# A change to a kernel

A Trainium2 kernel in raw Bass. Each change is traced through the code before it is run; then its result is given, and at the end why.

## The inputs

From the reference program:

~~~python
D_MODEL = 1024
BATCH = 1
SEQ = 512
DEPTH = 1
GRID_W = 64
Q_BLOCK = 128
ROPE_THETA = 10000.0
EPS = 1e-6
H_A = 8
QK_NOPE = 64
QK_ROPE = 32
V_DIM_A = 64
Q_LORA = 256
KV_LORA = 128
H_B = 8
KV_B = 2
HD_B = 64
D_FF = 4 * D_MODEL
PLE_DIM = 256
IN_SPLITS = [Q_LORA, KV_LORA + QK_ROPE, H_B * HD_B, KV_B * HD_B, KV_B * HD_B, D_MODEL, D_MODEL]
D_IN = sum(IN_SPLITS)
DEPTH_2 = 2
N_A_LAYERS = DEPTH_2 // 2
N_B_LAYERS = DEPTH_2 - N_A_LAYERS
GDN_HEADS = 8
GDN_DK = 128
GDN_DV = 128
GDN_QK_WIDTH = GDN_HEADS * GDN_DK
GDN_V_WIDTH = GDN_HEADS * GDN_DV
GDN_CONV = 4
GDN_CHUNK = 64
GDN_IN_WIDTH = 2 * GDN_QK_WIDTH + 2 * GDN_V_WIDTH + 2 * GDN_HEADS
FOX_HEADS = 16
FOX_HD = 64
FOX_WIDTH = FOX_HEADS * FOX_HD
FOX_QBLOCK = 128
KV_WIDTH = 2 * FOX_WIDTH + FOX_HEADS
D_FF_2 = int(math.ceil(8 * D_MODEL / 3 / 256) * 256)
RMS_EPS = 1e-6
_drawn_inputs = setup_inputs
def setup_inputs(seed=0):
    out = dict(first_inputs(seed))
    for name, value in second_inputs(seed + 1).items():
        if name != "x":
            out[name + "_2"] = value
    return out
def setup_inputs(seed=0):
    import zlib
    import numpy as np
    out = dict(_drawn_inputs(seed))
    spreads = {}
    factors = {'g_mix': 4.895, 'g_qa': 8.0, 'g_kva': 5.612, 'g_qn': 8.0, 'g_kn': 8.0, 'g_ple': 25.83}
    for name, (base, spread) in spreads.items():
        noise = np.random.default_rng([zlib.crc32(name.encode()), seed]).standard_normal(out[name].shape)
        drawn = base * np.exp(spread * noise) if base else spread * noise
        out[name] = __import__('jax').numpy.asarray(drawn.astype(out[name].dtype))
    for name, factor in factors.items():
        out[name] = (out[name] * factor).astype(out[name].dtype)
    return out
~~~

## The kernel

This version passes the check below. Parts that the changes do not touch are left out, as marked.

~~~python
import math
import numpy as np
P = 128
T = 512
TT = T // P
D = 1024
DT = D // P
EPS = 1e-6
GRID_W = 64
ROPE_THETA = 10000.0
HEADS = 8
NOPE, ROPE, DV_A = 64, 32, 64
# ... lines 13 to 42 left out
N_CONV = CONV_TAPS * 3 * GH
CONST_AT = {}
_col = 0
for _name, _n in [("identity", P), ("heads_of_pair", 2), ("ones", 1), ("causal_bias", P),
# ... lines 47 to 51 left out
def shape_constants():
    c = np.zeros((P, N_CONST), np.float32)
    def put(name, value):
        at, n = CONST_AT[name]
        c[:, at:at + n] = value
    row, col = np.arange(P)[:, None], np.arange(P)[None, :]
    put("identity", row == col)
# ... lines 59 to 81 left out
class Chunk:
    def __init__(self, first, i=0, per_turn=0):
        assert per_turn % 2 == 0
        self.slot = first % 2
        self.number = first + i * per_turn if per_turn else first
        self.uses = first // 2 + 1 + i * (per_turn // 2) if per_turn else first // 2 + 1
        self.first, self.i, self.per_turn = first, i, per_turn
# ... lines 89 to 92 left out
        self.place, self.at = place, at
# ... lines 94 to 117 left out
class Weights:
# ... lines 119 to 160 left out
        at = names.index(name)
# ... lines 162 to 165 left out
    def split_high(self, act, chunk):
        if chunk.first >= self.total:
            return
        width = self.width[chunk.first]
        act.wait_ge(self.loaded[chunk.slot], 16 * chunk.uses)
        if chunk.first in self.apart:
            act.wait_ge(self.products, self.apart[chunk.first][2])
        elif chunk.first >= 2:
            act.wait_ge(self.products, self.tiles_at(chunk, -1))
        self.nc.scalar.copy(self.high_of(chunk.first)[:, 0:width],
                            self.raw[:, chunk.slot, 0:width]).then_inc(self.high_ready, 1)
    def tiles_at(self, chunk, by=0):
        at = self.tiles_before[chunk.first + by]
# ... lines 179 to 192 left out
    def split_low_vector(self, dve, n):
        if n >= self.total:
            return
        width = self.width[n]
        dve.wait_ge(self.high_ready, n + 1)
        self.nc.vector.tensor_tensor(out=self.low_of(n)[:, 0:width],
                                     in0=self.raw[:, n % 2, 0:width],
                                     in1=self.high_of(n)[:, 0:width].bitcast(self.f32),
                                     op=self.sub).then_inc(self.low_ready, 1)
    def split_low_all(self, pool, name):
        first = self.start[name] + 1
        for turns, items in dict(self.plan)[name]:
# ... lines 205 to 220 left out
    def cols(matrix, kt, n, at, tiles=2):
# ... lines 222 to 302 left out
def build_program(nc, w, plan, constants, tables, out):
# ... lines 304 to 311 left out
    def place(name, at, shape, dtype=mybir.dt.float32):
        under = int(at * 256)
        if under == 0:
            with nc.sbuf_tensor(name, shape, dtype) as tensor:
                return tensor
        with nc.sbuf_tensor(name + "_under", [P, under], mybir.dt.float32), nc.sbuf_tensor(name, shape, dtype) as tensor:
            return tensor
    def stage(label, at=None):
        return Stage(nc, label, place, at)
    with ctx:
        weights = Weights(nc, enter, plan, w["weights"])
        const = enter(nc.sbuf_tensor("const", [P, N_SMALL_CONST], f32))
        gains = enter(nc.sbuf_tensor("gains", [P, N_GAINS], f32))
        conv = enter(nc.sbuf_tensor("conv", [P, N_CONV], f32))
        x = enter(nc.sbuf_tensor("x_stream", [P, DT, T], f32))
        square_sum = enter(nc.sbuf_tensor("square_sum", [P, T], f32))
        psum = enter(nc.psum_tensor("psum", [P, 8, T], f32))
# ... lines 329 to 331 left out
        identity, ones = constant("identity"), constant("ones")
# ... lines 333 to 335 left out
        def product(bank, w_parts, a_parts, first, last):
            (wh, wl), (ah, al) = w_parts, a_parts
            nc.tensor.matmul(bank, wh, ah, start=first, stop=False)
            nc.tensor.matmul(bank, wh, al, start=False, stop=False)
            return nc.tensor.matmul(bank, wl, ah, start=False, stop=last)
        def product_by_parts(pe, k, banks, w_parts, x_parts, high_done, low_done):
            (wh, wl), (xh, xl) = w_parts, x_parts
            columns = [(bank, slice(m * P, (m + 1) * P)) for m, bank in enumerate(banks)]
            pe.wait_ge(high_done, k + 1)
            for bank, sl in columns:
                nc.tensor.matmul(psum[:, bank, :], wh[:, k, sl], xh, start=k == 0, stop=False)
                nc.tensor.matmul(psum[:, bank, :], wl[:, k, sl], xh, start=False, stop=False)
            pe.wait_ge(low_done, k + 1)
            for bank, sl in columns:
                last = nc.tensor.matmul(psum[:, bank, :], wh[:, k, sl], xl, start=False, stop=k == DT - 1)
# ... lines 351 to 358 left out
        def front(gates, split, q_a, k_a, v_a, qk_b, v_b):
# ... lines 360 to 379 left out
            with stage("front", 152) as s:
                entry = NextEntry(s, "mixer", lambda t: gain("g_mix", t), split, factor, 6, 7, squares)
                latent_stat, head_stat = s.sbuf("latent_stat", [P, 3, 2 * TT], f32), s.sbuf("head_stat", [P, 3, 6 * TT * 2], f32)
# ... lines 383 to 399 left out
                with nc.Block() as block:
                    @block.sync
                    def _(sp):
# ... lines 403 to 409 left out
                        sp.dma_start(conv[:], w["conv"]).then_inc(conv_in, 16)
# ... lines 411 to 414 left out
                    def _(pe):
# ... lines 416 to 429 left out
                                    last = nc.tensor.matmul(psum[:, 6, at:at + 1], source[:, j * P:(j + 1) * P], ones, start=True, stop=True)
                            last.then_inc(latent_summed, 1)
                        def latent_spreads():
                            pe.wait_ge(latent_inverted, 1)
# ... lines 434 to 441 stand in the diff
                            for j in range(TT):
                                at = 16 + (n * TT + j) * 2
                                last = nc.tensor.matmul(psum[:, 6, at:at + 2], squares[:, n % 2, j * P:(j + 1) * P],
                                                        constant("heads_of_pair"), start=True, stop=True)
                            last.then_inc(head_summed, 1)
                        def spread_heads(n):
# ... lines 448 to 452 left out
                            for j in range(TT):
                                at = (n * TT + j) * 2
                                for half in range(2):
                                    last = nc.tensor.matmul(psum[half * HD_B:(half + 1) * HD_B, 6 + n % 2, j * P:(j + 1) * P],
                                                            head_stat[:, 2, at + half:at + half + 1].broadcast_to([P, HD_B]),
                                                            identity, start=True, stop=True)
# ... lines 459 to 467 left out
                        whole_tile(c0 + 1, 0, 2, split)
# ... lines 469 to 475 left out
                        for m in range(4, 9):
                            if m % 2 == 0:
                                chunk_ready(c0 + m // 2)
                            whole_tile(c0 + m // 2, m % 2, free(m), split)
# ... lines 480 to 485 left out
                        whole_tile(c0 + 4, 1, free(9), split)
# ... lines 487 to 491 left out
                        for n in range(Q_TILES):
                            bank = free(first_q + n)
                            for k in range(2):
                                last = product(psum[:, bank, :], [y[:, k, n * P:(n + 1) * P] for y in parts],
# ... lines 496 to 498 left out
                        for j in range(TT):
                            last = nc.tensor.transpose(psum[:, 7, j * P:(j + 1) * P], values[:, j * P:(j + 1) * P], identity)
# ... lines 501 to 513 left out
                        for g in range(n_gates):
                            if g % 2 == 0:
                                chunk_ready(gate_chunk + g // 2)
                            whole_tile(gate_chunk + g // 2, g % 2, free(first_gate + g), split)
# ... lines 518 to 520 left out
                    def _(act):
# ... lines 522 to 539 left out
                        nc.scalar.activation(latent_stat[:, 1, :], latent_stat[:, 0, :], ACT.Sqrt).then_inc(latent_root, 1)
# ... lines 541 to 587 left out
                    def _(dve):
# ... lines 589 to 591 left out
                        def low(c):
                            weights.split_low_vector(dve, c)
# ... lines 594 to 630 left out
                        for tile, size in ((0, Q_LORA), (1, KV_LORA)):
                            at = slice(TT * tile, TT * (tile + 1))
                            nc.vector.tensor_scalar(latent_stat[:, 0, at], psum[:, 6, TT * (1 + tile):TT * (2 + tile)], 1.0 / size, EPS,
                                                    ALU.mult, ALU.add).then_inc(latent_mean, 1)
                        dve.wait_ge(latent_root, 1)
                        nc.vector.reciprocal(latent_stat[:, 2, :], latent_stat[:, 1, :]).then_inc(latent_inverted, 1)
# ... lines 637 to 659 left out
                        for n in range(Q_TILES):
                            bank = (first_q + n) % 4
                            dve.wait_ge(weights.products, first_q + n + 1)
                            if n < n_q:
                                for side, rows in enumerate((lower, upper)):
                                    last = nc.vector.tensor_scalar(q_a[0:NOPE, 2 * n + side, :], psum[rows, bank, :], DQ_A ** -0.5, None,
                                                                   ALU.mult)
                            else:
                                last = nc.vector.tensor_copy(q_rope[:, n - n_q, :], psum[:, bank, :])
# ... lines 669 to 698 left out
        def attention(label, pairs, out_split, forget=False, prob=None, decayed=None, at=None):
# ... lines 700 to 702 left out
            with stage(label, at) as s:
# ... lines 704 to 722 left out
                with nc.Block() as block:
                    @block.tensor
                    def _(pe):
# ... lines 726 to 742 left out
                        def turn(u):
# ... lines 744 to 746 left out
                            for kt in range(blocks(u)):
                                last = nc.tensor.transpose(psum[:, 4 + u % 2, kt * P:(kt + 1) * P],
                                                           prob_tiles[:, u % 6, kt * P:(kt + 1) * P], identity)
# ... lines 750 to 818 left out
                    def _(act):
                        if forget:
                            nc.scalar.copy(identity_16[:], identity).then_inc(bias_ready, 1)
# ... lines 822 to 888 left out
        def whole_tile(chunk, m, bank, split):
            high, low = weights.parts(Chunk(chunk), DT)
            sl = slice(m * P, (m + 1) * P)
            for k in range(DT):
                last = product(psum[:, bank, :], (high[:, k, sl], low[:, k, sl]),
                               (split[:, 0, k, :], split[:, 1, k, :]), k == 0, k == DT - 1)
            last.then_inc(weights.products, 1)
        class NextEntry:
            def __init__(self, s, prefix, gain_at, split, factor, sum_bank, spread_bank, squares=None, root=True):
                self.gain_at, self.split, self.factor, self.squares, self.root_taken = gain_at, split, factor, squares, root
                self.sum_bank, self.spread_bank = sum_bank, spread_bank
# ... lines 900 to 905 left out
            def high(self, act, k):
                nc.scalar.activation(self.split[:, 0, k, :], x[:, k, :], ACT.Copy, scale=self.gain_at(k)).then_inc(self.high_done, 1)
# ... lines 908 to 947 left out
                for j in range(TT):
                    last = nc.tensor.matmul(psum[:, self.sum_bank, j:j + 1], square_sum[:, j * P:(j + 1) * P], ones,
                                            start=True, stop=True)
                last.then_inc(self.summed, 1)
# ... lines 952 to 959 stand in the diff
                nc.scalar.activation(self.stat[:, 1, :], self.stat[:, 0, :], ACT.Sqrt).then_inc(self.rooted, 1)
            def copy_factor(self, act):
                act.wait_ge(self.spread, 1)
                nc.scalar.copy(self.factor[:], psum[:, self.spread_bank, :]).then_inc(self.factor_ready, 1)
# ... lines 964 to 973 left out
        class Merge:
# ... lines 975 to 995 left out
            def scalar(self, act):
                weights.split_high(act, Chunk(self.start + 1))
                for i in range(2):
                    weights.split_high(act, Chunk(self.start + 2 * i + 2))
                    for m in range(4):
                        act.wait_ge(self.summed, 4 * i + m + 1)
                        nc.scalar.activation(self.merged[:, 0, 4 * i + m, :], self.part[:, 0, m, :], ACT.Copy,
                                             scale=0.5).then_inc(self.high_ready, 1)
                    weights.split_high(act, Chunk(self.start + 2 * i + 3))
            def vector(self, dve):
# ... lines 1006 to 1017 left out
                weights.split_low_vector(dve, self.start + 1)
                for i in range(2):
                    for m in range(4):
                        gate(i, 0, m)
                    weights.split_low_vector(dve, self.start + 2 * i + 2)
# ... lines 1023 to 1030 left out
                    weights.split_low_vector(dve, self.start + 2 * i + 3)
        class MixerOut:
# ... lines 1033 to 1037 left out
            def tensor(self, pe):
# ... lines 1039 to 1045 left out
                for t in range(2, DT):
# ... lines 1047 to 1050 left out
                    whole_tile(start + t // 2, t % 2, t % 4, merged)
# ... lines 1052 to 1058 left out
            def vector(self, dve):
# ... lines 1060 to 1062 left out
                for t in range(DT):
# ... lines 1064 to 1069 left out
                    if t % 2:
                        weights.split_low_vector(dve, self.start + t // 2 + 2)
        class Mlp:
# ... lines 1073 to 1085 left out
            def bank_of(self, half, i):
                return self.out_bank[i % 8] if half else i % 6
# ... lines 1088 to 1091 left out
            def tensor(self, pe):
                def up(half, c):
                    pe.wait_ge(weights.low_ready, self.up_chunk(half, c) + 1)
                    for m in range(2):
# ... lines 1096 to 1102 left out
                        whole_tile(self.up_chunk(half, c), m, self.bank_of(half, i), self.entry.split)
# ... lines 1104 to 1134 left out
            def scalar(self, act):
                weights.split_high(act, Chunk(self.start + 2))
                for half in range(2):
                    for i in range(self.half_tiles):
# ... lines 1139 to 1144 left out
                        nc.scalar.activation(self.relu[:, i % 2, :], psum[:, self.bank_of(half, i), :], ACT.Relu).then_inc(self.rectified, 1)
# ... lines 1146 to 1162 left out
            def vector(self, dve):
# ... lines 1164 to 1176 left out
                weights.split_low_vector(dve, self.start + 2)
                for half in range(2):
                    for i in range(self.half_tiles):
# ... lines 1180 to 1189 left out
                        if i % 2 and n > 1:
                            weights.split_low_vector(dve, self.up_chunk(half, i // 2) + 2)
                    if half == 1:
                        self.embedding.low(dve)
                    for c in range(self.half_chunks - 1):
                        weights.split_low_vector(dve, self.down_chunk(half, c) + 2)
                    if half == 0:
# ... lines 1197 to 1200 left out
                        weights.split_low_vector(dve, self.down_chunk(0, self.half_chunks - 1) + 2)
                for m in range(DT + 2):
# ... lines 1203 to 1209 left out
                    if m == 5:
                        weights.split_low_vector(dve, self.embedding.start + 1)
        class Embedding:
# ... lines 1213 to 1236 left out
            def keep(self, act, m):
                act.wait_ge(weights.products, weights.tiles_before[self.start] + m + 1)
                nc.scalar.activation(self.kept[:, m, :], psum[:, Mlp.out_bank[m], :], ACT.Copy, scale=0.5).then_inc(self.read, 1)
        class PleGate:
# ... lines 1241 to 1249 left out
            def tensor(self, pe):
                bank = Mlp.out_bank
# ... lines 1252 to 1254 left out
                for k in range(DT):
                    product_by_parts(pe, k, bank[0:2], (high, low), (self.entry.split[:, 0, k, :], self.entry.split[:, 1, k, :]),
# ... lines 1257 to 1261 left out
                for t in range(2, DT):
# ... lines 1263 to 1266 left out
                    whole_tile(self.start + t // 2, t % 2, bank[t % 4], self.entry.split)
# ... lines 1268 to 1289 left out
            def vector(self, dve):
                weights.split_low_vector(dve, self.start + 1)
# ... lines 1292 to 1294 left out
                for t in range(DT + 2):
# ... lines 1296 to 1301 left out
                    if t == 0:
                        weights.split_low_vector(dve, self.start + 2)
# ... lines 1304 to 1316 left out
                    if t % 2 and 1 < t < DT - 1:
                        weights.split_low_vector(dve, self.start + t // 2 + 2)
        class FinalEntry:
            sum_bank, factor_bank, residual_bank = 6, 7, 6
# ... lines 1321 to 1336 left out
            def first_high(self, act, t):
                if t == 0:
                    act.wait_ge(self.gains_ready, 1)
                nc.scalar.activation(self.first_split[:, 0, t, :], x[:, t, :], ACT.Copy,
# ... lines 1341 to 1391 left out
                nc.vector.reciprocal(inverted, self.stat[:, 4:6, :]).then_inc(self.inverted, 1)
            def roots(self, act):
                act.wait_ge(self.steps, 4)
                nc.scalar.activation(self.stat[:, 4:6, :], self.stat[:, 0:2, :], ACT.Sqrt).then_inc(self.rooted, 1)
# ... lines 1396 to 1408 stand in the diff
                nc.scalar.copy(self.factor, psum[:, self.factor_bank, :]).then_inc(self.factor_ready, 1)
            def copy_residual_factor(self, act):
                act.wait_ge(self.residual_spread, 1)
                nc.scalar.copy(self.residual_factor, psum[:, self.residual_bank, :]).then_inc(self.residual_ready, 1)
# ... lines 1413 to 1430 left out
        class Closing:
# ... lines 1432 to 1445 left out
            def tensor(self, pe):
# ... lines 1447 to 1454 left out
                    last = nc.tensor.matmul(psum[:, self.out_bank[1], j:j + 1], self.squares[:, (DT - 1) % 2, j * P:(j + 1) * P], ones,
                                            start=True, stop=True)
                last.then_inc(self.summed, 1)
# ... lines 1458 to 1465 stand in the diff
            def square(self, act, m):
                act.wait_ge(weights.products, self.last_tiles + m + 1)
                if m >= 3:
# ... lines 1469 to 1471 left out
                if m < 2:
                    nc.scalar.activation(self.saved_tiles[:, m, :], psum[:, self.out_bank[m], :], ACT.Copy,
# ... lines 1474 to 1537 left out
        class TokenClosing:
# ... lines 1539 to 1546 left out
            def turn_x(self, pe, j):
                if j >= 1:
                    pe.wait_ge(self.x_kept, j)
                for m in range(DT):
                    last = nc.tensor.transpose(psum[:, 6 + m // 4, m % 4 * P:(m % 4 + 1) * P], x[:, m, j * P:(j + 1) * P], identity)
# ... lines 1552 to 1612 left out
        class Projection:
# ... lines 1614 to 1618 left out
            def tensor(self, pe):
                start, split, before, out_bank = self.start, self.split, self.before, self.closing.out_bank
                def free(bank):
                    if before is not None:
                        before.wait_bank(pe, bank)
                    return bank
# ... lines 1625 to 1635 left out
                for c in range(1, self.chunks):
                    pe.wait_ge(weights.low_ready, start + c + 1)
                    for m in range(2):
                        whole_tile(start + c, m, free(out_bank[2 * c + m]), split)
# ... lines 1640 to 1651 left out
            def vector(self, dve):
                weights.split_low_vector(dve, self.start + 1)
                for c in range(self.chunks):
# ... lines 1655 to 1657 left out
                    if c + 2 <= self.chunks:
                        weights.split_low_vector(dve, self.start + c + 2)
                    if c + 2 == self.chunks:
                        weights.split_low_vector(dve, self.closing.next_chunk)
                self.closing.vector(dve)
        class GatedFeedForward:
# ... lines 1664 to 1673 left out
            def bank_of(f):
                return 2 * (f % 3)
            def sync(self, sp):
                weights.load_for(sp, self.label)
            def tensor(self, pe):
                start, f_tiles, split, bank_of, hidden = self.start, self.f_tiles, self.entry.split, self.bank_of, self.hidden
# ... lines 1680 to 1682 left out
                whole_tile(start + 2, 0, bank_of(2), split)
                self.entry.spread_factor(pe)
                whole_tile(start + 2, 1, bank_of(2) + 1, split)
                for f in range(3, f_tiles):
                    pe.wait_ge(weights.low_ready, start + f + 1)
                    pe.wait_ge(self.gate_ready, f - 2)
                    whole_tile(start + f, 0, bank_of(f), split)
                    pe.wait_ge(self.inner_ready, f - 2)
                    whole_tile(start + f, 1, bank_of(f) + 1, split)
# ... lines 1692 to 1747 left out
            def vector(self, dve):
                start, f_tiles, entry = self.start, self.f_tiles, self.entry
                weights.split_low_vector(dve, start + 2)
# ... lines 1751 to 1754 left out
                weights.split_low_vector(dve, start + 3)
                dve.wait_ge(entry.factor_ready, 1)
                for f in range(f_tiles):
                    bank = self.bank_of(f)
# ... lines 1759 to 1761 left out
                    nc.vector.tensor_tensor(out=self.gate[:, f % 2, :], in0=psum[:, bank, :], in1=entry.factor[:],
# ... lines 1763 to 1772 left out
                    nc.vector.scalar_tensor_tensor(out=self.inner[:, f % 2, :], in0=self.gated[:, f % 2, :], scalar=0.5,
                                                   in1=psum[:, bank + 1, :], op0=ALU.mult, op1=ALU.mult).then_inc(self.inner_ready, 1)
# ... lines 1775 to 1777 left out
                    if f >= 1:
                        weights.split_low_vector(dve, start + f + 3)
                for c in range(1, self.down_chunks - 1):
                    weights.split_low_vector(dve, start + f_tiles + c + 2)
                if not self.by_tokens:
                    weights.split_low_vector(dve, self.closing.next_chunk)
# ... lines 1784 to 1786 left out
        def copy_to(target, scale=None):
            def finish(bank, tile):
                if scale is None:
                    return nc.vector.tensor_copy(target[:, ds(tile, 1), :], psum[:, bank:bank + 1, :])
                return nc.vector.tensor_scalar(target[:, ds(tile, 1), :], psum[:, bank:bank + 1, :], scale, None, ALU.mult)
            return finish
        def gdn_project(ahead_of, split, qkv, z2, lower, columns, scratch, kept, spare, inverses):
            start = weights.start["gdn_in"]
            order = [GH + i for i in range(GH)] + [i for i in range(GH)] + [2 * GH + i for i in range(GH)]
            n_tiles = len(order)
            z_chunk = start + 1 + n_tiles // 2
            NH = TT * GH
            to_rows, solver_rows, inverse_out, inverse_t_out, inverse_in, rows_out = kept
            inverse, inverse_t = inverses
            def chunk_of(o):
                return start + o // 2 + (1 if o >= 2 else 0)
            def tile_done(o):
# ... lines 1804 to 1810 stand in the diff
                decay = s.sbuf("decay", [P, GH, P], f32)
                grown = s.sbuf("grown", [P, 2, GH, P], f32)
                masks = s.sbuf("masks", [P, 2, P], f32)
                gate_gain = place("gate_gain", 153, [P, P])
# ... lines 1815 to 1823 left out
                (bank_free, tap_done, convolved, tanh_ready, activated, z_read, squared, rows_summed, rows_logged, logs_turned, selector_ready, consts_in, col_dve, col_act, col_pe,
                 rows_written, diff_ready, diff_exp, kk_done, lower_ready, solver_in, made, taken, eye_in, rows_at) = [s.sem(n) for n in (
                    "bank_free", "tap_done", "convolved", "tanh_ready", "activated", "z_read", "squared", "rows_summed", "rows_logged", "logs_turned", "selector_ready", "consts_in",
# ... lines 1827 to 1843 left out
                with nc.Block() as block:
                    @block.sync
                    def _(sp_):
# ... lines 1847 to 1857 left out
                        for n in range(TT):
                            if n >= 2:
                                sp_.wait_ge(diff_ready, n - 1)
                            sp_.dma_start(grown[:, n % 2, :, :].rearrange("p h t -> p (h t)"),
                                          to_rows[0, n * GH:(n + 1) * GH, :].rearrange("(o h) t -> o (h t)", o=1).broadcast_to([P, GH * P])
# ... lines 1863 to 1899 left out
                    def _(pe):
# ... lines 1901 to 1910 left out
                        def turn_logs(side):
                            pe.wait_ge(rows_logged, side + 1)
                            for n in range(TT):
                                last = nc.tensor.transpose(psum[:, log_bank[side], n * P:(n + 1) * P],
                                                           row_logs[:, side, n * P:(n + 1) * P], identity)
# ... lines 1916 to 1943 left out
                        for k in range(DT):
                            product_by_parts(pe, k, (2, 3), (high, low), (split[:, 0, k, :], split[:, 1, k, :]),
                                             entry.high_done, entry.low_done)
# ... lines 1947 to 1954 stand in the diff
                                    last = nc.tensor.transpose(psum[:, 4, j * 2 * GH:(j + 1) * 2 * GH], ba_rows[:, j * P:(j + 1) * P],
                                                               identity[0:2 * GH, 0:2 * GH])
                                last.then_inc(ba_turned, 1)
                            if o == GH + 2:
                                row_sums(0)
                            if o == GH + 4:
# ... lines 1961 to 1963 left out
                                nc.tensor.matmul(psum[:, 4, 3 * NH:4 * NH], ones.broadcast_to([P, P]), g, start=True, stop=True).then_inc(col_pe, 1)
                            if o == GH + 5:
                                pe.wait_ge(col_dve, 8)
                                nc.tensor.transpose(psum[0:NH, 5, P:2 * P], R1, identity).then_inc(col_pe, 1)
# ... lines 1968 to 1973 left out
                        for side in range(2):
                            for half in range(2):
# ... lines 1976 to 1978 left out
                                for j in range(TT):
                                    if half == 0:
                                        if side == 0:
                                            pe.wait_ge(bank_free, n_tiles - 3 + j)
# ... lines 1983 to 1985 left out
                                    for k in range(4):
                                        a = 4 * half + k
                                        token = [split[:, n, a, j * P:(j + 1) * P] for n in range(2)]
                                        last = product(psum[:, gate_banks[side][j], :], token, [p[:, k, :] for p in parts], a == 0, a == DT - 1)
# ... lines 1990 to 1992 left out
                                if side == half == 0:
                                    pe.wait_ge(col_dve, 12)
                                    nc.tensor.transpose(psum[0:NH, 5, 3 * P:4 * P], R2, identity).then_inc(col_pe, 1)
                    @block.scalar
                    def _(act):
# ... lines 1998 to 2010 left out
                        for o in range(n_tiles):
                            tile = order[o]
                            act.wait_ge(weights.products, tile_done(o))
                            if o < 2:
# ... lines 2015 to 2026 stand in the diff
                                i = o - 1 if o <= GH else o - 5
                                act.wait_ge(activated, i + 1)
                                nc.scalar.activation(squares_of(i), qkv[:, order[i], :], ACT.Square).then_inc(squared, 1)
# ... lines 2030 to 2047 left out
                        for side in range(2):
                            weights.split_high(act, Chunk(z_chunk + 2 + 2 * side))
                            for j in range(TT):
                                o = n_tiles + TT * side + j
# ... lines 2052 to 2055 left out
                                nc.scalar.activation(tanh[:, o % 2, :], psum[:, gate_banks[side][j], :], ACT.Tanh, scale=0.5).then_inc(tanh_ready, 1)
# ... lines 2057 to 2072 left out
                    def _(dve):
                        ahead.vector(dve)
                        weights.split_low_vector(dve, start + 1)
                        entry.factors(dve)
                        weights.split_low_vector(dve, start + 2)
                        entry.operand(dve)
                        weights.split_low_vector(dve, start + 3)
# ... lines 2080 to 2102 left out
                        def solve(j):
# ... lines 2104 to 2112 left out
                            nc.vector.tensor_tensor(out=part, in0=M[:, j, j + 1:SOLVE].unsqueeze(2).broadcast_to([P, rest, done]),
                                                    in1=X[:, j, 0:done].unsqueeze(1).broadcast_to([P, rest, done]), op=ALU.mult).then_inc(made, 1)
# ... lines 2115 to 2117 left out
                        def column_step(o):
                            if o == 4:
# ... lines 2120 to 2123 left out
                                nc.vector.tensor_tensor(out=y[:, :, GH:2 * GH], in0=ba[:, :, GH:2 * GH],
                                                        in1=head_row[:, 1, :].unsqueeze(1).broadcast_to([P, TT, GH]), op=ALU.add).then_inc(col_dve, 1)
# ... lines 2126 to 2130 left out
                            if o == GH + 3:
# ... lines 2132 to 2134 left out
                                nc.vector.scalar_tensor_tensor(out=per_chunk(g), in0=sp[:, :, GH:2 * GH], scalar=-1.0,
                                                               in1=head_row[:, 2, :].unsqueeze(1).broadcast_to([P, TT, GH]),
# ... lines 2137 to 2165 left out
                        beside = {n_tiles - 2: (0, 1), n_tiles - 1: (2, 3)}
                        for o in range(n_tiles):
                            tile = order[o]
                            dve.wait_ge(tap_done, o + 1)
                            for tap in (2, 1, 0):
                                back = 3 - tap
                                if tap < 2:
# ... lines 2173 to 2179 stand in the diff
                                entry.residual(dve, o - 2)
                            for step in beside.get(o, ()):
                                solve(step)
# ... lines 2183 to 2191 stand in the diff
                        for step in range(8, 14):
                            solve(step)
                        weights.split_low_vector(dve, z_chunk + 2)
# ... lines 2195 to 2203 left out
                        weights.split_low_vector(dve, z_chunk + 3)
                        for side in range(2):
                            for j in range(TT):
                                o = n_tiles + TT * side + j
                                dve.wait_ge(tanh_ready, o + 1)
                                dve.wait_ge(activated, o - 1)
                                nc.vector.scalar_tensor_tensor(out=mixed[:, o % 2, :].rearrange("p (h c) -> p h c", h=4),
                                                               in0=psum[:, gate_banks[side][j], :].rearrange("p (h c) -> p h c", h=4), scalar=0.5,
                                                               in1=gate_gain[:].unsqueeze(1).broadcast_to([P, 4, P]),
                                                               op0=ALU.mult, op1=ALU.mult).then_inc(z_read, 1)
                                dve.wait_ge(z_read, TT * side + j + 1)
                                nc.vector.scalar_tensor_tensor(out=z2[:, j, side * T:(side + 1) * T], in0=tanh[:, o % 2, :], scalar=1.0,
                                                               in1=mixed[:, o % 2, :], op0=ALU.add, op1=ALU.mult).then_inc(activated, 1)
                            if side == 0:
                                weights.split_low_vector(dve, z_chunk + 4)
        class GdnChain:
            def __init__(self, s, qkv, z2, lower, columns, kept, spare, inverses, split):
# ... lines 2221 to 2243 left out
                def column(c, n, half):
                    at = n * GH + 4 * half
                    return c[:, at:at + 4].unsqueeze(2).broadcast_to([P, 4, P])
                def bank(job):
                    return job_of[job] % 8
                def result(job):
                    return psum[:, bank(job), :].rearrange("p (h c) -> p h c", h=4)
                def wait_job(engine, job):
                    engine.wait_ge(done, job_of[job] + 1)
                def tensor(pe):
# ... lines 2254 to 2259 left out
                    def keys_turned(n):
                        for half in range(2):
                            b = take(("kt", n, half), (kd_ready, 2 * n + half + 1))
                            for i, h in enumerate(half_heads[half]):
                                last = nc.tensor.transpose(psum[:, b, i * P:(i + 1) * P], of(GH, h, n), identity)
                            last.then_inc(done, 1)
                    def values_turned(n):
                        for half in range(2):
                            b = take(("vt", n, half), (bv_ready, 2 * n + half + 1))
                            for i, h in enumerate(half_heads[half]):
                                last = nc.tensor.transpose(psum[:, b, i * P:(i + 1) * P], of(2 * GH, h, n), identity)
# ... lines 2271 to 2361 left out
                    def turn(n):
                        for half in range(2):
                            pe.wait_ge(gated, 2 * n + half + 1)
                            b = take(("turn", n, half), (turn_low, 2 * n + half + 1))
                            for i, h in enumerate(half_heads[half]):
                                last = nc.tensor.transpose(psum[:, b, i * P:(i + 1) * P], z2[:, n, h * P:(h + 1) * P], identity)
# ... lines 2368 to 2399 left out
                def sync(sp):
# ... lines 2401 to 2403 left out
                    for n in range(TT):
# ... lines 2405 to 2408 left out
                        sp.dma_start(grown[:].rearrange("p h t -> p (h t)"),
                                     to_rows[1, n * GH:(n + 1) * GH, :].rearrange("(o h) t -> o (h t)", o=1).broadcast_to([P, GH * P])
# ... lines 2411 to 2417 left out
                def scalar(act):
# ... lines 2419 to 2425 left out
                    def first_copy(n):
                        for p in range(2):
# ... lines 2428 to 2431 left out
                            nc.scalar.copy(y5[z:z + SOLVE, :, :], psum[z:z + SOLVE, bank(("y5", n, p)), 0:GH * SOLVE]
                                           .rearrange("p (h c) -> p h c", h=GH)).then_inc(y5_ready, 1)
                    def second_copy(n):
# ... lines 2435 to 2437 left out
                        nc.scalar.copy(y6[64:P, :, :], psum[64:P, bank(("y6", n, 0)), :].rearrange("p (h c) -> p h c", h=GH)
# ... lines 2439 to 2491 left out
                def vector(dve):
# ... lines 2493 to 2521 left out
                    def level5(n):
                        for p, name in ((0, "u5"), (0, "t5"), (1, "u5")):
# ... lines 2524 to 2526 left out
                            source = psum[rows, bank((name, n, p)), 0:GH * SOLVE].rearrange("p (h c) -> p h c", h=GH)
                            target = inverse_t[rows, n, :, z:z + SOLVE] if name == "u5" else inverse[rows, n, :, 0:SOLVE]
                            nc.vector.tensor_scalar(target, source, -1.0, None, ALU.mult).then_inc(u5_ready, 1)
                    def level6(n):
                        wait_job(dve, ("u6", n, 0))
                        nc.vector.tensor_scalar(inverse_t[0:64, n, :, 64:P], psum[0:64, bank(("u6", n, 0)), :]
# ... lines 2533 to 2643 left out
        class ForgetIn:
# ... lines 2645 to 2658 left out
            def chunk_of(self, o):
                return self.start + (o // 2 if o < 4 else o // 2 + 1)
            def tile_done(self, o):
                return weights.tiles_before[self.chunk_of(o)] + o % 2 + 1
# ... lines 2663 to 2669 left out
            def tensor(self, pe):
# ... lines 2671 to 2681 left out
                for o in range(4, 2 * DT):
                    if o % 2 == 0:
                        pe.wait_ge(weights.low_ready, self.chunk_of(o) + 1)
# ... lines 2685 to 2688 left out
                    whole_tile(self.chunk_of(o), o % 2, self.banks[o % 6], split if o < DT else self.query_split)
# ... lines 2690 to 2707 left out
            def scalar(self, act):
# ... lines 2709 to 2728 left out
                for h in range(FOX_HEADS):
                    act.dma_start(self.minus_c[:, h, :], self.kept[h:h + 1, :].broadcast_to([P, T])).then_inc(self.minus_c_in, 16)
# ... lines 2731 to 2784 left out
        gates, split = place("gates", 0, [P, 2 * DT, T]), place("split", 32, [P, 2, DT, T], f32r)
# ... lines 2786 to 2799 left out
        late, factor = place("late_squares", 136, [P, DT, T]), place("factor2", 152, [P, T])
# ... lines 2801 to 2853 left out
        def projection(s, label, layer, entry, operand, before=None):
# ... lines 2855 to 2858 left out
        def feed_forward(s, layer, entry, before, following=None, next_chunk=None, next_squares=None):
# ... lines 2860 to 2966 left out
~~~

## The check

Each version is built for the chip and then run in the instruction-level simulator with its race detector on. The run must end, and the outputs must be finite and agree with the reference within bounds. A version can fail by a data race, a semaphore race, a deadlock, NaN or inf, wrong values, a read of memory that it has not written, or a refusal by the build. The simulator fills memory that was never written with NaN and refuses most reads of bytes that still belong to an earlier tile.

## Change 1, to the kernel above

~~~diff
--- before.py
+++ after.py
@@ -434,8 +434,8 @@
                             for tile in range(2):
                                 for j in range(TT):
                                     at = TT * tile + j
-                                    last = nc.tensor.matmul(psum[:, 4 + tile, j * P:(j + 1) * P],
-                                                            latent_stat[:, 2, at:at + 1].broadcast_to([P, P]), identity, start=True, stop=True)
+                                    last = nc.tensor.transpose(psum[:, 4 + tile, j * P:(j + 1) * P],
+                                                            latent_stat[:, 2, at:at + 1].broadcast_to([P, P]), identity)
                                 last.then_inc(latent_spread, 1)
                         def head_sums(n):
                             pe.wait_ge(head_squared, n + 1)
@@ -952,8 +952,8 @@
             def spread_factor(self, pe):
                 pe.wait_ge(self.inverted, 1)
                 for j in range(TT):
-                    last = nc.tensor.matmul(psum[:, self.spread_bank, j * P:(j + 1) * P],
-                                            self.stat[:, 2, j:j + 1].broadcast_to([P, P]), identity, start=True, stop=True)
+                    last = nc.tensor.transpose(psum[:, self.spread_bank, j * P:(j + 1) * P],
+                                            self.stat[:, 2, j:j + 1].broadcast_to([P, P]), identity)
                 last.then_inc(self.spread, 1)
             def root(self, act):
                 act.wait_ge(self.mean, 1)
@@ -1396,13 +1396,13 @@
             def spread_factors(self, pe):
                 pe.wait_ge(self.inverted, 1)
                 for j in range(TT):
-                    last = nc.tensor.matmul(psum[:, self.factor_bank, j * P:(j + 1) * P],
-                                            self.stat[:, 7, j:j + 1].broadcast_to([P, P]), identity, start=True, stop=True)
+                    last = nc.tensor.transpose(psum[:, self.factor_bank, j * P:(j + 1) * P],
+                                            self.stat[:, 7, j:j + 1].broadcast_to([P, P]), identity)
                 last.then_inc(self.spread, 1)
             def spread_residual(self, pe):
                 for j in range(TT):
-                    last = nc.tensor.matmul(psum[:, self.residual_bank, j * P:(j + 1) * P],
-                                            self.stat[:, 6, j:j + 1].broadcast_to([P, P]), identity, start=True, stop=True)
+                    last = nc.tensor.transpose(psum[:, self.residual_bank, j * P:(j + 1) * P],
+                                            self.stat[:, 6, j:j + 1].broadcast_to([P, P]), identity)
                 last.then_inc(self.residual_spread, 1)
             def copy_factor(self, act):
                 act.wait_ge(self.spread, 1)
@@ -1458,8 +1458,8 @@
                 pe.wait_ge(self.inverted, 1)
                 bank = self.out_bank[1]
                 for j in range(TT):
-                    last = nc.tensor.matmul(psum[:, bank, j * P:(j + 1) * P], self.stat[:, 2, j:j + 1].broadcast_to([P, P]),
-                                            identity, start=True, stop=True)
+                    last = nc.tensor.transpose(psum[:, bank, j * P:(j + 1) * P], self.stat[:, 2, j:j + 1].broadcast_to([P, P]),
+                                            identity)
                 last.then_inc(self.spread, 1)
             def load_roots(self, act):
                 nc.scalar.activation(self.stat[:, 3, 0:1], ones, ACT.Sqrt)
@@ -1804,7 +1804,12 @@
                 return weights.tiles_before[chunk_of(o)] + o % 2 + 1
             def gate_done(side, j):
                 return weights.tiles_before[z_chunk + 2 * side + 1] + j + 1
-            gate_banks = ((0, 1, 2, 3), (4, 6, 7, 5))
+            def bank_of(o):
+                return o if o < 4 else 5 if o == 4 else (o - 1) % 4
+            gate_banks = ((3, 0, 1, 2), (4, 6, 7, 5))
+            highs_behind, lows_behind = [
+                dict([(1, start + 4), (o, start + 5), (5, start + 6), (8, start + 7)] +
+                     [(late, chunk_of(late) + 2) for late in range(11, n_tiles, 2)]) for o in (2, 3)]
             with stage("gdn_in", 133) as s:
                 mixed, tanh = spare[:, 0:2, :], spare[:, 2:4, :]
                 row_logs = s.sbuf("row_logs", [P, 2, T], f32)
@@ -1947,8 +1952,9 @@
                         for o in range(4, n_tiles):
                             if o % 2 == 0:
                                 pe.wait_ge(weights.low_ready, chunk_of(o) + 1)
-                            pe.wait_ge(bank_free, o - 3)
-                            whole_tile(chunk_of(o), o % 2, o % 4, split)
+                            if o > 4:
+                                pe.wait_ge(bank_free, o - 4 if o < 9 else o - 3)
+                            whole_tile(chunk_of(o), o % 2, bank_of(o), split)
                             if o == 4:
                                 pe.wait_ge(ba_ready, 1)
                                 for j in range(TT):
@@ -2015,12 +2021,10 @@
                                 act.wait_ge(first_scaled, o + 1)
                             if o >= 2:
                                 act.wait_ge(activated, o - 1)
-                            nc.scalar.activation(mixed[:, o % 2, :], psum[:, o % 4, :], ACT.Copy,
+                            nc.scalar.activation(mixed[:, o % 2, :], psum[:, bank_of(o), :], ACT.Copy,
                                                  scale=conv[:, tile + 3 * n_tiles:tile + 3 * n_tiles + 1]).then_inc(tap_done, 1)
-                            if o in (1, 3):
-                                weights.split_high(act, Chunk(chunk_of(o + 2) + 2))
-                            if o % 2 and o >= 7:
-                                weights.split_high(act, Chunk(chunk_of(o) + 2))
+                            if o in highs_behind:
+                                weights.split_high(act, Chunk(highs_behind[o]))
                             act.wait_ge(bank_free, o + 1)
                             nc.scalar.activation(tanh[:, o % 2, :], mixed[:, o % 2, :], ACT.Tanh, scale=0.5).then_inc(tanh_ready, 1)
                             if 1 <= o <= GH or GH + 5 <= o < 2 * GH + 5:
@@ -2173,7 +2177,7 @@
                                     dve.wait_ge(convolved, 2 * o + back - 1)
                                 at = tile + tap * n_tiles
                                 nc.vector.scalar_tensor_tensor(
-                                    out=mixed[:, o % 2, back:T], in0=psum[:, o % 4, 0:T - back], scalar=conv[:, at:at + 1],
+                                    out=mixed[:, o % 2, back:T], in0=psum[:, bank_of(o), 0:T - back], scalar=conv[:, at:at + 1],
                                     in1=mixed[:, o % 2, back:T], op0=ALU.mult, op1=ALU.add).then_inc(bank_free if tap == 0 else convolved, 1)
                             column_step(o)
                             if 2 <= o < DT + 2:
@@ -2183,9 +2187,8 @@
                             dve.wait_ge(tanh_ready, o + 1)
                             nc.vector.scalar_tensor_tensor(out=qkv[:, tile, :], in0=tanh[:, o % 2, :], scalar=1.0, in1=mixed[:, o % 2, :],
                                                            op0=ALU.add, op1=ALU.mult).then_inc(activated, 1)
-                            c = chunk_of(o) + 2
-                            if o % 2 and o >= 2:
-                                weights.split_low_vector(dve, c)
+                            if o in lows_behind:
+                                weights.split_low_vector(dve, lows_behind[o])
                         for step in range(4, 8):
                             solve(step)
                         query_rows()
~~~

### Trace

**Step 1. The hunks, in order.**
- 434, `latent_spreads`: four products per tile into banks 4 and 5 become `transpose` of a broadcast `latent_stat` column. `latent_spread` is kept.
- 952, `spread_factor`: the same on `self.spread_bank`, semaphore `spread`.
- 1396, `spread_factors` and `spread_residual`: the same on banks 7 and 6.
- 1458, Closing: the same on `out_bank[1]`.
- 1804: new `bank_of`, reordered `gate_banks[0]`, dicts `highs_behind` and `lows_behind`.
- 1947: the PE's `bank_free` wait and bank for tiles 4 to 23.
- 2015: the ScalarE tap reads `bank_of(o)`, and high splits follow the dict.
- 2173 and 2183: the VectorE taps read `bank_of(o)`, and low splits follow the dict.

**Step 2. Value and legality of the transposes.** The old form gives `lhsT.T @ rhs` with lhsT[p, m] = stat[p, j], so out[m, n] = stat[n, j]. The Trainium skill's TensorE page gives transpose as `out = in.T @ identity`, which is the same sum and the same orientation. The output is [128, 128] fp32 in PSUM, and `stat`, `latent_stat` and `identity` are fp32. The PSUM page says that a transpose writes the input dtype uncast; here that is 4 bytes, so the 2-byte pairing rule does not apply. A step-0 free dimension was already an operand of the old product.

**Step 3. Flags in the spread banks.** Could the transposes disturb an open accumulation? The old products had `start=True`, which already cleared the bank's bits at each of the four column blocks. The transposes touch the same bank at the same points of the PE stream, and nothing is accumulated onto these blocks. The increment stays on the last instruction, and matmuls complete in program order. All five sites close this way.

**Step 4. Bank map.** GH = 8, so n_tiles = 24. `bank_of` gives 0, 1, 2, 3 for tiles 0 to 3, 5 for tile 4, then 0, 1, 2, 3 for tiles 5 to 8, 0 for tile 9, and so on. Tiles 20, 21, 22, 23 get 3, 0, 1, 2. Each bank's previous tile must have been read:
- tile 5, bank 0, previous tile 0: needs `bank_free` 1, waits 5-4 = 1;
- tile 8, bank 3, previous tile 3: needs 4, waits 4;
- tile 9, bank 0, previous tile 5: needs 6, waits 9-3 = 6;
- tile 14, bank 1, previous tile 10: needs 11, waits 11;
- tile 23, bank 2, previous tile 19: needs 20, waits 20.

`bank_free` is incremented at tap 0. That tap waits `convolved`, whose increments follow the other VectorE reads. The ScalarE read precedes through `tap_done`, which VectorE awaits first. The count is exact at every trip.

**Step 5. Gates.** Side 0 waits `bank_free` of `n_tiles - 3 + j`: 21, 22, 23, 24. Banks 3, 0, 1, 2 were last held by tiles 20, 21, 22, 23, which need exactly 21 to 24. The old order (0, 1, 2, 3) would have been wrong here, and it was changed. The product, the Tanh and the `z_read` instruction all index `gate_banks[side][j]`.

**Step 6. Bank 5 after tile 4.** Tile 4's readers finish at `bank_free` 5. The first printed later write to bank 5 is R1's transpose at o = 13, in PE order after the wait for `bank_free` 10. `row_sums(0)` at o = 10 comes after `bank_free` 7, so even a hidden use of bank 5 there is covered. The ba transposes at o = 4 go to bank 4, a different bank from tile 4's.

**Step 7. Bank 5 before tile 4.** Tile 4 has lost its wait. Who used bank 5 earlier in this block? The PE still waits `low_ready` of start+4, that is, the low part of chunk start+3. VectorE issues that split after `ahead.vector(dve)`, `entry.factors(dve)` and `entry.operand(dve)`. If the factor was spread in bank 5, its copy must precede a scaling that uses it, though the body of `operand` is left out.

The ba product (chunk start+1) is the remaining question. Its bank is in left-out lines, and tile 4 is issued before `pe.wait_ge(ba_ready, 1)`. If it sat in bank 5, tile 4 would overwrite it unread. No printed line places it there, so this stays a residual risk rather than a finding.

**Step 8. Split lists.** `chunk_of(11)+2` = start+8, and `chunk_of(23)+2` = start+14. Highs: 1→4, 2→5, 5→6, 8→7, 11→8, 13→9, up to 23→14. Lows: 1→4, 3→5, 5→6, 8→7, 11→8, up to 23→14. Each chunk from 4 to 14 appears once in ascending order, so `high_ready` and `low_ready` keep their meaning. The next ones, z_chunk+2 = start+15, follow in both streams. `start` and `chunk_of` are defined before the comprehension.

**Step 9. Overwriting a weight slot early.** `split_high` waits `products` for `tiles_at(chunk, -1)`, all tiles before chunk c-1. For start+5 this covers tiles 4 and 5 of start+3. `split_low_vector` waits `high_ready` n+1, which follows that wait on ScalarE, so its slot is free too. Moving the calls cannot bypass these waits. The `apart` chunks wait on their own product count, also independent of the call's place.

**Step 10. Can the earlier calls deadlock?**
- ScalarE o = 1, high start+4: needs tile 3, which precedes the PE loop. VectorE o = 1 then makes its low part.
- ScalarE o = 2, high start+5: needs tile 5. Tile 4 has no bank wait; tile 5 needs `bank_free` 1, from VectorE o = 0, and `ba_ready`. The setter of `ba_ready` is left out. Its columns are consumed from `column_step(4)`, and the old call at o = 3 also needed tile 5, so only a setter inside ScalarE's trip 3 or behind it could be newly trapped.
- ScalarE o = 5, high start+6: needs tile 7, which needs low start+4 (VectorE o = 1) and `bank_free` 3 (VectorE o = 2, with tap 3 issued).
- VectorE o = 3, low start+5: its high was issued at ScalarE o = 2.
- ScalarE o = 8, high start+7: needs tile 9, which needs low start+5 and `bank_free` 6 from VectorE o = 5. Neither depends on ScalarE's tanh of o = 8. The row sums after tile 10 are not in this chain, so the square of o = 8, issued behind the split, is not trapped.
- Tile 10 needs low start+6, made at VectorE o = 5; tile 12 needs low start+7, made at o = 8, with `bank_free` 9.
- ScalarE o = 11, high start+8: needs tile 11, with `bank_free` 8. From here on the calls stand where they stood.
- Last, o = 23, high start+14: needs chunk start+12, tiles 22 and 23. Tile 23 needs `bank_free` 20, which is past.

No cycle appears in the printed waits.

**Step 11. The `mixed` and `tanh` buffers.** ScalarE still waits `activated` o-1 before writing `mixed[:, o % 2]`, and the split sits between the tap and the tanh as it did. VectorE's split follows the `activated` increment. No buffer gains a new reader.

**Step 12. Weighing.** Bank numbers, wait counts, gate order and split order all agree. The riskiest new access is tile 4's write to bank 5 without a `bank_free` wait: ahead of it stands `pe.wait_ge(weights.low_ready, chunk_of(o) + 1)`, and behind it the `bank_free` 10 wait before R1. What remains open is the hidden bank of the ba product. The forecast is a pass.

Verdict before the run: it passes the check (chance of passing: 83 in 100).

### Result

The version passed the check. It also gave the right result on a Trainium2 chip.

## Why change 1 passed

A near version failed with a data race:

~~~text
PsumBankConflict: PSUM bank conflict (core 0): Activation READ(psum) and the earlier PE WRITE(psum) both use PSUM bank 0, partitions 0-31, and nothing orders them: the earlier instruction is PE instruction #3799 and engine Activation is only synchronized with PE instructions through #3724.
Prior Instruction I-5860 :  PE Matmult out=[dt.float32@psum_set:[[4096, 128], [1, 512]]] in=[dt.float32r@split_set:[[8192, 128], [1, 512]], dt.float32r@weights_low_set+2176:[[4096, 128], [1, 128]]] start_tensor_calc=False stop_tensor_calc=False tile_size=(128, 128) tile_position=(0, 0) 
[cut]
~~~

From that version to this one:

~~~diff
--- before.py
+++ after.py
@@ -1954,5 +1954,5 @@
                                 pe.wait_ge(weights.low_ready, chunk_of(o) + 1)
                             if o > 4:
-                                pe.wait_ge(bank_free, o - 4)
+                                pe.wait_ge(bank_free, o - 4 if o < 9 else o - 3)
                             whole_tile(chunk_of(o), o % 2, bank_of(o), split)
                             if o == 4:
~~~

The easiest place to break is tile 9. `bank_of` gives tile 4 bank 5, then cycles tiles 5 to 8 through banks 0 to 3. Tile 9 is the first to reuse a bank in that shifted cycle: bank 0, last held by tile 5. Tile 5's reads are finished only at `bank_free` 6, and `o - 4 if o < 9 else o - 3` gives 6 at o = 9.

Tiles 5 to 8 replace tiles 0 to 3 and need 1 to 4, which `o - 4` gives exactly. From tile 9 on, each bank's previous tile is o - 4, so o - 3 completions are needed.

The near version kept `o - 4`, so tile 9 waited for 5, a count reached before tile 5's taps are known to be done. The message reports a ScalarE read and an earlier PE write in bank 0, with nothing ordering them. The pair is likely tile 5's tap and tile 9's third product. PE #3799 is 75 after #3724, which is three whole tiles of 24 matmuls plus three. Its low weights and high split match `product`'s third matmul.

The rule against two engines in one bank and quadrant comes from the PSUM page and the message; the required counts come from the code. The Trainium skill's PSUM page calls such a collision a hardware error, so the near version would likely do harm on a chip (not run).

The trace in hindsight. The forecast was right. Step 4 decided it: its line "tile 9, bank 0, previous tile 5: needs 6, waits 9-3 = 6" is the very count that the near version gets wrong. Step 5 closes the gate banks with the same counts. Step 10 misplaces one bound: the old split at o = 3 stood behind the tap of trip 3, so a setter of `ba_ready` would be newly trapped only between the new split in ScalarE's trip 2 and that point, which includes the rest of trip 2, while one behind the old split was trapped before as well. The pass shows that no deadlock arises there, and the verdict does not change. Step 12 ranks tile 4's write to bank 5 as the riskiest access, while the near run broke on a bank of the shifted cycle, likely at tile 9, which step 4 had already closed.

Step 7 left the ba product's bank open and step 10 left the setter of `ba_ready` open, both on left-out lines. The simulator pass shows no race and no deadlock there in this program, without printing those lines. The separate chip run gave the right result.

To carry over. When one tile is moved out of a rotating PSUM bank cycle, recompute for each later tile which tile last held its bank. Check the `bank_free` count on both sides of the point where the reuse distance changes, here tiles 8 and 9, and for the gates that take the banks over.
